# A change to a kernel

A Trainium2 kernel in Tile for eight cores. Each change is traced through the code before it is run; then its result is given, and at the end why.

## The inputs

From the reference program:

~~~python
D_MODEL = 1024
BATCH = 1
SEQ = 256
DEPTH = 2
PLE_DIM = 256
MIX_WIDTH = D_MODEL
RET_HEAD_DIM = 128
RET_HEADS = (MIX_WIDTH // 2) // RET_HEAD_DIM
RET_WIDTH = RET_HEADS * RET_HEAD_DIM
MOBA_HEAD_DIM = 128
MOBA_HEADS = (MIX_WIDTH - RET_WIDTH) // MOBA_HEAD_DIM
MOBA_WIDTH = MOBA_HEADS * MOBA_HEAD_DIM
SPLIT_SIZES = [RET_WIDTH] * 4 + [MOBA_WIDTH] * 4
IN_WIDTH = sum(SPLIT_SIZES)
RET_CHUNK = 128
MOBA_BLOCK = 256
MOBA_TOPK = 3
MOBA_Q_CHUNK = 64
N_BUCKETS = 32
MAX_DISTANCE = 2048
ROPE_THETA = 10000.0
EPS = 1e-6
NEG_INF = -1e30
kernel_name = "hymba_retention_moba_hybrid"
_drawn_inputs = setup_float32
def setup_float32(seed: int = 0) -> dict:
    key = jax.random.key(0)
    ks = jax.random.split(key, 12)
    f = jnp.float32
    nrm = jax.random.normal
    return {
        "x": nrm(ks[0], (BATCH, SEQ, D_MODEL), f),
        "p": nrm(ks[1], (DEPTH, BATCH, SEQ, PLE_DIM), f),
        "norm_g": 1.0 + 0.02 * nrm(ks[2], (DEPTH, D_MODEL), f),
        "w_in": nrm(ks[3], (DEPTH, D_MODEL, IN_WIDTH), f) * D_MODEL ** -0.5,
        "ret_norm_g": 1.0 + 0.02 * nrm(ks[4], (DEPTH, RET_WIDTH), f),
        "q_norm_g": 1.0 + 0.02 * nrm(ks[5], (DEPTH, MOBA_HEAD_DIM), f),
        "k_norm_g": 1.0 + 0.02 * nrm(ks[6], (DEPTH, MOBA_HEAD_DIM), f),
        "rel_bias": 0.5 * nrm(ks[7], (N_BUCKETS, MOBA_HEADS), f),
        "w_out": nrm(ks[8], (DEPTH, MIX_WIDTH, D_MODEL), f) * MIX_WIDTH ** -0.5,
        "w_ple": nrm(ks[9], (DEPTH, PLE_DIM, D_MODEL), f) * PLE_DIM ** -0.5,
        "ple_norm_g": 1.0 + 0.02 * nrm(ks[10], (DEPTH, D_MODEL), f),
        "w_ple_gate": nrm(ks[11], (DEPTH, D_MODEL, D_MODEL), f) * D_MODEL ** -0.5,
    }
def setup_float32(seed=0):
    import zlib
    import numpy as np
    out = dict(_drawn_inputs(seed))
    spreads = {}
    factors = {'ret_norm_g': 5.927,
     'q_norm_g': 8.0,
     'k_norm_g': 8.0,
     'ple_norm_g': 4.621,
     'rel_bias': 5.015}
    for name, (base, spread) in spreads.items():
        noise = np.random.default_rng([zlib.crc32(name.encode()), seed]).standard_normal(out[name].shape)
        drawn = base * np.exp(spread * noise) if base else spread * noise
        out[name] = __import__('jax').numpy.asarray(drawn.astype(out[name].dtype))
    for name, factor in factors.items():
        out[name] = (out[name] * factor).astype(out[name].dtype)
    return out
def setup_inputs():
    return {k: jnp.asarray(v).astype(jnp.bfloat16) for k, v in setup_float32(0).items()}
~~~

## The kernel

This version passes the check below. Lines that stand in the diff are not repeated here, as marked.

~~~python
import contextlib
import math
import ml_dtypes
import numpy as np
import concourse.bass as bass
# ... lines 6 to 11 stand in the diff
EPS = 1e-6
S = 256
ALL = ("core_a", "core_b", "hbm")
DM = 1024
def input_shard_spec():
    return {
        "w_in": (None, None, "core_a"),
        "rel_bias": (None, ("core_b", "hbm")),
        "ret_norm_g": (None, ("core_b", "hbm")),
        "w_out": (None, None, ALL),
        "w_ple_gate": (None, None, ALL),
# ... lines 23 to 30 stand in the diff
    half = 64
    inv = (10000.0 ** (-np.arange(half, dtype=np.float32) / half)).astype(np.float32)
    ang = pos[:, None] * inv[None, :]
# ... lines 34 to 71 stand in the diff
    for k in range(384):
        dist = 255 - k
        if dist < 0:
            oh[32, k] = 1.0
        elif dist < 16:
            oh[dist, k] = 1.0
        else:
            v = np.float32(np.log(np.float32(dist) / np.float32(16))) / np.float32(math.log(2048 / 16)) * np.float32(16)
            oh[min(31, 16 + int(v)), k] = 1.0
    return oh
def kernel(tc, ins, outs):
    nc = tc.nc
    out = outs[0]
    x, p, w_in = ins["x"], ins["p"], ins["w_in"]
    v, a, g, pe, sp = nc.vector, nc.scalar, nc.gpsimd, nc.tensor, nc.sync
    tabs_d = nc.inline_tensor(core_tables().reshape(8 * 128, F_TAB), name="core_tabs")
    oh_d = nc.inline_tensor(bucket_onehot().astype(ml_dtypes.bfloat16), name="bucket_oh")
    id_d = nc.inline_tensor(np.eye(128).astype(ml_dtypes.bfloat16), name="ident_c")
    idf_d = nc.inline_tensor(np.eye(128).astype(np.float32), name="identf_c")
    pid = sp.partition_id()
    hoff = (pid % 4) * 128
    with contextlib.ExitStack() as st:
        cp = st.enter_context(tc.sbuf_pool(name="const", bufs=1))
        wk = st.enter_context(tc.sbuf_pool(name="work", bufs=2))
        dr = st.enter_context(tc.tile_pool(name="dram", bufs=1, space=bass.MemoryType.DRAM))
        ps = st.enter_context(tc.psum_pool(name="ps", bufs=2))
        def T(shape, dt, name):
            return cp.tile(shape, dt, name=name)
# ... lines 100 to 106 stand in the diff
        wo = [T([128, 8, 128], BF, f"wo{l}") for l in range(2)]
        wg = [T([128, 8, 128], BF, f"wg{l}") for l in range(2)]
        wpl = T([128, 2, 2, 128], BF, "wpl")
        tab = T([128, F_TAB], F32, "tab")
        ident = T([128, 128], BF, "ident")
# ... lines 112 to 122 stand in the diff
            src = w_in[l].rearrange("(k q) (j c) -> q k j c", q=128, j=4)
# ... lines 124 to 165 stand in the diff
            D["os", l, t] = T([128, 128], BF, f"os{l}{t}")
            D["oA", l, t] = T([128, 8, 128], BF, f"oA{l}{t}")
            D["x1s", l, t] = T([128, 128], BF, f"x1s{l}{t}")
            D["x1A", l, t] = T([128, 8, 128], BF, f"x1A{l}{t}")
            D["r1s", l, t] = T([1, 128], F32, f"r1s{l}{t}")
            D["r1A", l, t] = T([8, 128], F32, f"r1A{l}{t}")
            D["x2s", l, t] = T([128, 128], BF, f"x2s{l}{t}")
            D["x2A", l, t] = T([128, 8, 128], BF, f"x2A{l}{t}")
# ... lines 174 to 181 stand in the diff
        def gather(name, l, t, rows=False):
            o, i = D[name + "A", l, t], D[name + "s", l, t]
            sem = sems.pop(0)
# ... lines 185 to 198 stand in the diff
                if k % 2 == 0:
# ... lines 200 to 242 stand in the diff
                    tp = P([128, 256], "tr", "tpp", BF)
# ... lines 244 to 331 stand in the diff
                v.tensor_tensor_reduce(
                    qkr[:, h * 128:(h + 1) * 128], ra[:, h * 128:(h + 1) * 128],
                    rbt[:, h].rearrange("p a c -> p (a c)"), sqk[:, h:h + 1], 0.0, OP.add, OP.add, junk[:, h:h + 1])
            tp = P([128, 2, 128], "tr", "tpqk", BF)
            for h in range(2):
                pe.transpose(tp[:, h, :], qkr[:, h * 128:(h + 1) * 128], ident[:])
            kq = qkT[l]
            a.copy(kq[:, :, t * 128:(t + 1) * 128], tp[:])
            n = 128 * (t + 1)
            sp_ = P([128, 256], "mm", "sps_")
            pe.matmul(sp_[:, 0:n], kq[:, 0, t * 128:(t + 1) * 128], kq[:, 1, 0:n], start=True, stop=True)
            ns = W([128, 256], F32, "ns")
            nmx = W([128, 1], F32, "nmx")
            v.tensor_tensor_reduce(ns[:, 0:n], sp_[:, 0:n], tb[:, 256 - n:256], -1.0, 3e38, OP.add, OP.min, nmx[:])
# ... lines 346 to 369 stand in the diff
            RT = W([128, 256], BF, "RT")
# ... lines 371 to 376 stand in the diff
            v.tensor_scalar(t1b[:], t1[:], tab[:, 9:10], None, OP.add)
            tp2 = P([128, 256], "tr", "tpe", BF)
            for kb in range(t + 1):
                pe.transpose(tp2[:, kb * 128:(kb + 1) * 128], E[:, kb * 128:(kb + 1) * 128], ident[:])
            ET = W([128, 256], BF, "ET")
            a.activation(ET[:, 0:n], tp2[:, 0:n], AF.Copy, scale=f_c)
            op_ = P([128, 128], "mm", "op_")
            for kb in range(t + 1):
                pe.matmul(op_[:], RT[:, kb * 128:(kb + 1) * 128], vb[l, kb][:], start=(kb == 0), stop=False)
            for kb in range(t + 1):
                pe.matmul(op_[:], ET[:, kb * 128:(kb + 1) * 128], vb[l, kb][:], start=False, stop=(kb == t))
# ... lines 388 to 407 stand in the diff
            v.tensor_tensor(x1s[:], yp[:], xres[l][t][:], OP.add)
# ... lines 409 to 485 stand in the diff
        stage_b(0, 0)
        emit_ple2()
        stage_c(0, 0)
# ... lines 489 to 495 stand in the diff
        stage_a(1, 0)
        stage_a(1, 1)
        stage_b(1, 0)
        stage_c(1, 0)
        stage_b(1, 1)
        stage_c(1, 1)
~~~

## The check

Each version is built for the chip and then run in the instruction-level simulator with its race detector on. The run must end, and the outputs must be finite and agree with the reference within bounds. A version can fail by a data race, a semaphore race, a deadlock, NaN or inf, wrong values, a read of memory that it has not written, or a refusal by the build. The simulator fills memory that was never written with NaN and refuses most reads of bytes that still belong to an earlier tile. Tile gives a tile its slot at its first write; tiles of one tag take their slots in the order in which the code first writes them, while other ready work may be reordered; a deadlock over slots is found when the kernel is built.

## Change 1, to the kernel above

~~~diff
--- before.py
+++ after.py
@@ -6,6 +6,7 @@
 from concourse import mybir
 BF = mybir.dt.bfloat16
 F32 = mybir.dt.float32
+I32 = mybir.dt.int32
 AF = mybir.ActivationFunctionType
 OP = mybir.AluOpType
 GROUPS = [list(range(8))]
@@ -23,8 +24,8 @@
         "w_ple": (None, None, ALL),
         "ple_norm_g": (None, ALL),
     }
-NCOL = 16
-F_TAB = NCOL + 128 + 512
+NCOL = 24
+F_TAB = NCOL + 128 + 256
 def core_tables():
     tab = np.zeros((8, 128, F_TAB), np.float32)
     pos = np.arange(S, dtype=np.float32)
@@ -34,38 +35,37 @@
     cos = np.cos(ang).astype(np.float32)
     sin = np.sin(ang).astype(np.float32)
     tri = (np.arange(128)[:, None] <= np.arange(128)[None, :]).astype(np.float32)
+    rd = math.sqrt(128.0)
+    i = np.arange(128)
     for c in range(8):
         moba = c >= 4
         f = 1.0 if moba else 0.0
         log_g = math.log1p(-(2.0 ** (-5.0 - (c % 4))))
-        i = np.arange(128)
         for t in range(2):
             n = t * 128 + i
             if moba:
-                tab[c, :, 0 + t] = -0.5 * math.log(128.0)
-                tab[c, :, 2 + t] = 0.0
+                tab[c, :, 2 * t] = EPS * rd
+                tab[c, :, 2 * t + 1] = EPS * rd
             else:
-                tab[c, :, 0 + t] = n * log_g
-                tab[c, :, 2 + t] = -n * log_g - 0.5 * math.log(128.0)
+                tab[c, :, 2 * t] = rd * np.exp(-2.0 * n * log_g)
+                tab[c, :, 2 * t + 1] = rd * np.exp(2.0 * n * log_g)
         tab[c, :, 4] = f
         tab[c, :, 5] = 1.0 - f
-        tab[c, :, 6] = f / 128.0
-        tab[c, :, 7] = f * EPS + (1.0 - f)
+        tab[c, :, 6] = f * rd / 128.0
+        tab[c, :, 7] = 0.5 * f
         tab[c, :, 8] = (1.0 - f) / 128.0
         tab[c, :, 9] = (1.0 - f) * EPS
         tab[c, :, 10] = -(1.0 - f) / 128.0
         tab[c, :, 11] = np.where(i < 32, f, 1.0)
-        tab[c, :, 12] = EPS
+        tab[c, :, 12] = 0.5 * (1.0 - f)
+        for j in range(4):
+            tab[c, :, 16 + j] = (i % 4 == j)
         tab[c, :, NCOL:NCOL + 128] = (1.0 - f) * tri
         for t in range(2):
-            o = NCOL + 128 + t * 256
+            o = NCOL + 128 + t * 128
             if not moba:
-                cc = cos[t * 128:(t + 1) * 128]
-                ss = sin[t * 128:(t + 1) * 128]
-                tab[c, :, o:o + 64] = cc
-                tab[c, :, o + 64:o + 128] = cc
-                tab[c, :, o + 128:o + 192] = -ss
-                tab[c, :, o + 192:o + 256] = ss
+                tab[c, :, o:o + 64] = cos[t * 128:(t + 1) * 128]
+                tab[c, :, o + 64:o + 128] = sin[t * 128:(t + 1) * 128]
     return tab
 def bucket_onehot():
     oh = np.zeros((33, 384), np.float32)
@@ -100,7 +100,27 @@
         def W(shape, dt, name, bufs=None):
             return wk.tile(shape, dt, name=name) if bufs is None else wk.tile(shape, dt, name=name, bufs=bufs)
         def P(shape, tag, name, dt=F32):
-            return ps.tile(shape, dt, tag=tag, name=name)
+            return ps.tile(shape, dt, tag=tag, name=name, bufs={"xp": 1, "y": 1}.get(tag, 2))
+        def rsqrt(arg, n, tag, iters=2):
+            y = W([128, n], F32, tag + "y0")
+            v.tensor_scalar(y[:].bitcast(I32), arg.bitcast(I32), -0.5, float(0x5F375A86), OP.mult, OP.add)
+            sgn = 1.0
+            for it in range(iters):
+                t_ = W([128, n], F32, f"{tag}t{it}")
+                if n == 1:
+                    v.scalar_tensor_tensor(t_[:], y[:], arg, y[:], OP.mult, OP.mult)
+                else:
+                    v.tensor_tensor(t_[:], y[:], y[:], OP.mult)
+                    v.tensor_tensor(t_[:], t_[:], arg, OP.mult)
+                y2 = W([128, n], F32, f"{tag}y{it + 1}")
+                if it == 0:
+                    v.tensor_scalar(t_[:], t_[:], -0.5, 1.5, OP.mult, OP.add)
+                    v.tensor_tensor(y2[:], t_[:], y[:], OP.mult)
+                else:
+                    v.tensor_scalar(t_[:], t_[:], -0.5, 1.5, OP.mult, OP.add)
+                    v.tensor_tensor(y2[:], t_[:], y[:], OP.mult)
+                y = y2
+            return y
         x_sb = [T([128, DM], BF, f"x_sb{t}") for t in range(2)]
         wqk = [[T([128, 4, 2, 128], BF, f"wqk{l}{h}") for h in range(2)] for l in range(2)]
         wvz = [[T([128, 4, 2, 128], BF, f"wvz{l}{h}") for h in range(2)] for l in range(2)]
@@ -112,11 +132,11 @@
         identf = T([128, 128], F32, "identf")
         oh = T([33, 384], BF, "oh")
         rb = T([33, 1], BF, "rb")
-        vrow = T([18, 128], BF, "vrow")
+        vrow = T([16, 128], BF, "vrow")
         grow = T([1, 128], BF, "grow")
         gqk = T([128, 2, 2, 128], BF, "gqk")
         rg = T([128, 2, 128], BF, "rg")
-        plb = T([128, 128], BF, "plb")
+        plb = T([128, 2, 128], BF, "plb")
         xo = T([128, 2, 128], BF, "xo")
         p_sb = T([128, 2, 2, 256], BF, "p_sb")
         def load_win(l, dst, j0, eng):
@@ -124,42 +144,41 @@
             for h in range(2):
                 for j in range(2):
                     eng.dma_start(out=dst[l][h][:, :, j, :], in_=src[:, 4 * h:4 * h + 4, j0 + j, bass.ds(hoff, 128)])
-        def load_sq(l):
+        def load_wo(l):
             sp.dma_start(out=wo[l][:], in_=ins["w_out"][l].rearrange("(k q) c -> q k c", q=128))
+        def load_wg(l):
             sp.dma_start(out=wg[l][:], in_=ins["w_ple_gate"][l].rearrange("(k q) c -> q k c", q=128))
         a.dma_start(out=ident[:], in_=id_d[:, :])
+        a.dma_start(out=vrow[:], in_=ins["norm_g"][:, :].rearrange("l (k c) -> (l k) c", c=128))
         sp.dma_start(out=x_sb[0][:], in_=x[0, 0:128, :])
+        load_win(0, wqk, 0, sp)
+        a.dma_start(out=rb[0:32, :], in_=ins["rel_bias"][:, :])
+        a.dma_start(out=oh[:], in_=oh_d[:, :])
+        v.memset(rb[32:33, :], -1e30)
+        sp.dma_start(out=tab[:], in_=tabs_d[bass.ds(pid * 128, 128), :])
         sp.dma_start(out=x_sb[1][:], in_=x[0, 128:256, :])
-        a.dma_start(out=vrow[0:16, :], in_=ins["norm_g"][:, :].rearrange("l (k c) -> (l k) c", c=128))
-        a.dma_start(out=vrow[16:18, :], in_=ins["ple_norm_g"][:, :])
-        v.memset(rb[32:33, :], -1e30)
-        load_win(0, wqk, 0, sp)
-        sp.dma_start(out=tab[:], in_=tabs_d[bass.ds(pid * 128, 128), :])
         a.dma_start(out=gqk[:, :, 0, :], in_=ins["q_norm_g"][:, :].partition_broadcast(128))
         a.dma_start(out=gqk[:, :, 1, :], in_=ins["k_norm_g"][:, :].partition_broadcast(128))
-        a.dma_start(out=rb[0:32, :], in_=ins["rel_bias"][:, :])
-        a.dma_start(out=oh[:], in_=oh_d[:, :])
         load_win(0, wvz, 2, sp)
         sp.dma_start(out=rg[:], in_=ins["ret_norm_g"][:, :].partition_broadcast(128))
         sp.dma_start(out=grow[:], in_=ins["norm_g"][1:2, bass.ds(pid * 128, 128)])
         sp.dma_start(out=xo[:], in_=x[0].rearrange("(t q) d -> q t d", t=2)[:, :, bass.ds(pid * 128, 128)])
-        sp.dma_start(out=wo[0][:], in_=ins["w_out"][0].rearrange("(k q) c -> q k c", q=128))
-        for l in range(2):
-            sp.dma_start(out=p_sb[:, l], in_=p[l, 0].rearrange("(t q) d -> q t d", t=2))
-            sp.dma_start(out=wpl[:, l], in_=ins["w_ple"][l].rearrange("(k q) c -> q k c", q=128))
-        sp.dma_start(out=wg[0][:], in_=ins["w_ple_gate"][0].rearrange("(k q) c -> q k c", q=128))
-        sp.dma_start(out=identf[:], in_=idf_d[:, :])
-        sp.dma_start(out=plb[:], in_=ins["ple_norm_g"][1:2, :].partition_broadcast(128))
+        load_wo(0)
+        def load_rest0():
+            for l in range(2):
+                sp.dma_start(out=p_sb[:, l], in_=p[l, 0].rearrange("(t q) d -> q t d", t=2))
+                sp.dma_start(out=wpl[:, l], in_=ins["w_ple"][l].rearrange("(k q) c -> q k c", q=128))
+            sp.dma_start(out=identf[:], in_=idf_d[:, :])
+            sp.dma_start(out=plb[:], in_=ins["ple_norm_g"][:, :].partition_broadcast(128))
+            load_wg(0)
+        load_rest0()
         f_c = tab[:, 4:5]
         nf_c = tab[:, 5:6]
-        eps_c = tab[:, 12:13]
         mask = tab[:, NCOL:NCOL + 128]
         ones = T([128, 128], BF, "ones")
         v.memset(ones[:], 1.0)
         onesf = T([8, 128], F32, "onesf")
         v.memset(onesf[:], 1.0)
-        epst = T([128, 1], F32, "epst")
-        v.memset(epst[:], EPS)
         LT = [(l, t) for l in range(2) for t in range(2)]
         D = {}
         for l, t in LT:
@@ -174,8 +193,8 @@
             if l == 0:
                 D["r2s", l, t] = T([1, 128], F32, f"r2s{l}{t}")
                 D["r2A", l, t] = T([8, 128], F32, f"r2A{l}{t}")
-        D["prs", 0, 0] = T([1, 512], F32, "prs")
-        D["prA", 0, 0] = T([8, 512], F32, "prA")
+        D["prs", 0, 0] = T([4, 128], F32, "prs")
+        D["prA", 0, 0] = T([32, 128], F32, "prA")
         outs_ = [d[:] for (n, _, _), d in D.items() if n.endswith("A")]
         cc = st.enter_context(tc.collective(replica_groups=GROUPS, shared_outs=outs_, sems=len(outs_)))
         sems = list(cc.sems)
@@ -185,14 +204,14 @@
             n = cc.remote_dma_broadcast_einops(
                 o[:], i[:], remote_sem=sem, repeat="R p f -> S (R p) f" if rows else "R p f -> S p R f")
             cc.wait_inc(sem, n, acquire=[o[:]])
-        gT = T([128, 18], F32, "gT")
-        tp = P([128, 18], "tr", "tpv", BF)
-        pe.transpose(tp[:], vrow[:], ident[0:18, 0:18])
+        gT = T([128, 16], F32, "gT")
+        tp = P([128, 16], "tr", "tpv", BF)
+        pe.transpose(tp[:], vrow[:], ident[0:16, 0:16])
         v.tensor_copy(gT[:], tp[:])
         xT = [T([128, 8, 128], BF, f"xT{t}") for t in range(2)]
         ssx = T([128, 2], F32, "ssx")
         jx = T([128, DM], BF, "jx")
-        for t in range(2):
+        def emit_xt(t):
             for k in range(8):
                 tp = P([128, 128], "tr", "tpx", BF)
                 pe.transpose(tp[:], x_sb[t][:, k * 128:(k + 1) * 128], ident[:])
@@ -200,43 +219,44 @@
                     v.tensor_scalar(xT[t][:, k, :], tp[:], gT[:, k:k + 1], None, OP.mult)
                 else:
                     a.activation(xT[t][:, k, :], tp[:], AF.Copy, scale=gT[:, k:k + 1])
-        for t in range(2):
             a.activation(jx[:], x_sb[t][:], AF.Square, accum_out=ssx[:, t:t + 1])
-        Ce = [[T([128, 256], F32, f"ce{l}{t}") for t in range(2)] for l in range(2)]
+        Ce = [[T([128, 2, 128], F32, f"ce{l}{t}") for t in range(2)] for l in range(2)]
+        def cs(t, i):
+            o = NCOL + 128 + t * 128 + i * 64
+            return tab[:, o:o + 64]
         def emit_ce(l, t):
-            o = NCOL + 128 + t * 256
             for h in range(2):
-                v.scalar_tensor_tensor(Ce[l][t][:, h * 128:(h + 1) * 128], gqk[:, l, h, :], f_c, tab[:, o:o + 128], OP.mult, OP.add)
-        emit_ce(0, 0)
-        emit_ce(0, 1)
+                v.scalar_tensor_tensor(
+                    Ce[l][t][:, h, :].rearrange("q (a c) -> q a c", a=2), gqk[:, l, h, :].rearrange("q (a c) -> q a c", a=2), f_c,
+                    cs(t, 0).unsqueeze(1).to_broadcast([128, 2, 64]), OP.mult, OP.add)
         tb = T([128, 256], F32, "tb")
         rbB = T([33, 128], BF, "rbB")
         bsb = T([128, 384], F32, "bsb")
-        v.tensor_scalar(rbB[:], rb[:, 0:1].to_broadcast([33, 128]), tab[0:33, 11:12], None, OP.mult)
-        bps = P([128, 384], "mm", "bps")
-        pe.matmul(bps[:], rbB[:], oh[:], start=True, stop=True)
-        a.copy(bsb[:], bps[:])
-        bdr = dr.tile([128 * 384], F32, name="bdr")
-        a.dma_start(out=bdr[:].rearrange("(p c) -> p c", p=128), in_=bsb[:])
-        a.dma_start(out=tb[:], in_=bdr[127:127 + 128 * 383].rearrange("(p c) -> p c", c=383)[:, 0:256])
+        def emit_bias():
+            v.tensor_scalar(rbB[:], rb[:, 0:1].to_broadcast([33, 128]), tab[0:33, 11:12], None, OP.mult)
+            for c0, c1 in ((0, 256), (256, 384)):
+                bps = P([128, c1 - c0], "mm", "bps")
+                pe.matmul(bps[:], rbB[:], oh[:, c0:c1], start=True, stop=True)
+                a.copy(bsb[:, c0:c1], bps[:])
+            bdr = dr.tile([128 * 384], F32, name="bdr")
+            a.dma_start(out=bdr[:].rearrange("(p c) -> p c", p=128), in_=bsb[:])
+            a.dma_start(out=tb[:], in_=bdr[127:127 + 128 * 383].rearrange("(p c) -> p c", c=383)[:, 0:256])
         Gn = T([128, 2, 128], F32, "Gn")
-        g.tensor_scalar(Gn[:], rg[:], nf_c, f_c, OP.mult, OP.add)
         xres = [[T([128, 128], F32, f"xres{l}{t}") for t in range(2)] for l in range(2)]
-        x2tok = [T([128, 128], F32, f"x2tok{t}") for t in range(2)]
-        eT = [T([128, 128], F32, f"eT{t}") for t in range(2)]
-        eg = [T([128, 128], F32, f"eg{t}") for t in range(2)]
-        etok = [T([128, 128], F32, f"etok{t}") for t in range(2)]
+        xe = [[T([128, 128], F32, f"xe{l}{t}") for t in range(2)] for l in range(2)]
+        e05 = [[T([128, 128], F32, f"e05{l}{t}") for t in range(2)] for l in range(2)]
         gown = T([128, 1], F32, "gown")
-        tpg = P([128, 1], "tr", "tpg", BF)
-        pe.transpose(tpg[:], grow[:], ident[0:1, 0:1])
-        v.tensor_copy(gown[:], tpg[:])
         def emit_own():
+            v.tensor_scalar(Gn[:], rg[:], tab[:, 12:13], tab[:, 7:8], OP.mult, OP.add)
+            tpg = P([128, 1], "tr", "tpg", BF)
+            pe.transpose(tpg[:], grow[:], ident[0:1, 0:1])
+            v.tensor_copy(gown[:], tpg[:])
             for t in range(2):
                 tp = P([128, 128], "tr", "tpo", BF)
                 pe.transpose(tp[:], xo[:, t, :], ident[:])
                 v.tensor_copy(xres[0][t][:], tp[:])
-        pps = {}
         pT = T([128, 2, 2, 256], BF, "pT")
+        pss = T([128, 4], F32, "pss")
         def emit_ple1():
             for l in range(2):
                 for t in range(2):
@@ -244,88 +264,63 @@
                     for k in range(2):
                         pe.transpose(tp[:, k * 128:(k + 1) * 128], p_sb[:, l, t, k * 128:(k + 1) * 128], ident[:])
                     v.tensor_copy(pT[:, l, :, t * 128:(t + 1) * 128], tp[:].rearrange("q (k c) -> q k c", k=2))
-            pq = T([128, 2, 256], BF, "pq")
+            jp = W([128, 128], BF, "jp", 1)
             for l in range(2):
-                pp = P([128, 256], "mm", "pp")
-                for k in range(2):
-                    pe.matmul(pp[:], wpl[:, l, k, :], pT[:, l, k, :], start=(k == 0), stop=(k == 1))
-                a.activation(pq[:, l, :], pp[:], AF.Square)
-                if l == 0:
-                    for t in range(2):
-                        v.tensor_copy(eT[t][:], pp[:, t * 128:(t + 1) * 128])
-            for t in range(2):
-                pp = P([128, 128], "mm", "pp2")
-                for k in range(2):
-                    pe.matmul(pp[:], pT[:, 1, k, t * 128:(t + 1) * 128], wpl[:, 1, k, :], start=(k == 0), stop=(k == 1))
-                v.tensor_copy(etok[t][:], pp[:])
-            prp = P([1, 512], "mm", "prp")
-            pe.matmul(prp[:], ones[:, 0:1], pq[:].rearrange("q l c -> q (l c)"), start=True, stop=True)
+                for t in range(2):
+                    pp = P([128, 128], "mm", "pp")
+                    for k in range(2):
+                        pe.matmul(pp[:], pT[:, l, k, t * 128:(t + 1) * 128], wpl[:, l, k, :], start=(k == 0), stop=(k == 1))
+                    a.activation(jp[:], pp[:], AF.Square, accum_out=pss[:, 2 * l + t:2 * l + t + 1])
+                    v.tensor_tensor(e05[l][t][:], pp[:], plb[:, l, :], OP.mult)
+            prp = P([4, 128], "tr", "prp")
+            pe.transpose(prp[:], pss[:], identf[:])
             v.tensor_copy(D["prs", 0, 0][:], prp[:])
             gather("pr", 0, 0, rows=True)
         def emit_ple2():
-            prA = D["prA", 0, 0]
-            rp = P([128, 256], "mm", "rpp")
-            pe.matmul(rp[:], onesf[:], prA[:, 0:256], start=True, stop=True)
-            l1 = W([128, 256], F32, "pl1", 1)
-            a.activation(l1[:], rp[:], AF.Ln, scale=1.0 / DM, bias=epst[:])
-            r1 = W([128, 256], F32, "pr1", 1)
-            a.activation(r1[:], l1[:], AF.Exp, scale=-0.5)
+            rt = P([128, 4], "mm", "rtp")
+            pe.matmul(rt[:], D["prA", 0, 0][:], tab[0:32, 16:20], start=True, stop=True)
+            wr = W([128, 4], F32, "wr", 1)
+            v.tensor_scalar(wr[:], rt[:], 4.0 / DM, 4.0 * EPS, OP.mult, OP.add)
+            r2 = rsqrt(wr[:], 4, "rp")
+            for l in range(2):
+                for t in range(2):
+                    g.tensor_scalar(e05[l][t][:], e05[l][t][:], r2[:, 2 * l + t:2 * l + t + 1], None, OP.mult)
             for t in range(2):
-                v.scalar_tensor_tensor(eT[t][:], eT[t][:], gT[:, 16:17], r1[:, t * 128:(t + 1) * 128], OP.mult, OP.mult)
-                v.tensor_scalar(eg[t][:], eT[t][:], gown[:], None, OP.mult)
-            rt = P([128, 2], "mm", "rtp")
-            for t in range(2):
-                pe.matmul(rt[:, t:t + 1], prA[:, 256 + t * 128:384 + t * 128], onesf[:, 0:1], start=True, stop=True)
-            l2 = W([128, 2], F32, "pl2", 1)
-            a.activation(l2[:], rt[:], AF.Ln, scale=1.0 / DM, bias=epst[:])
-            r2 = W([128, 2], F32, "pr2", 1)
-            a.activation(r2[:], l2[:], AF.Exp, scale=-0.5)
-            for t in range(2):
-                v.scalar_tensor_tensor(etok[t][:], etok[t][:], r2[:, t:t + 1], plb[:], OP.mult, OP.mult)
+                g.tensor_tensor(xe[0][t][:], e05[0][t][:], xo[:, t, :], OP.add)
         qkT = [T([128, 2, 256], BF, f"qkT{l}") for l in range(2)]
         vb = {}
         def stage_a(l, t):
             src = xT[t] if l == 0 else D["x2A", 0, t]
-            qp = P([128, 256], "qk", "qkp")
-            for k in range(8):
-                pe.matmul(qp[:], src[:, k, :], wqk[l][k // 4][:, k % 4].rearrange("q j c -> q (j c)"), start=(k == 0), stop=(k == 7))
-            vz = P([128, 256], "vz", "vzp")
-            for k in range(8):
-                pe.matmul(vz[:], src[:, k, :], wvz[l][k // 4][:, k % 4].rearrange("q j c -> q (j c)"), start=(k == 0), stop=(k == 7))
+            pj = P([128, 512], "pj", "pj")
+            qp, vz = pj[:, 0:256], pj[:, 256:512]
+            for k in range(8):
+                pe.matmul(qp, src[:, k, :], wqk[l][k // 4][:, k % 4].rearrange("q j c -> q (j c)"), start=(k == 0), stop=(k == 7))
+            for k in range(8):
+                pe.matmul(vz, src[:, k, :], wvz[l][k // 4][:, k % 4].rearrange("q j c -> q (j c)"), start=(k == 0), stop=(k == 7))
             if l == 0:
                 ss = ssx[:, t:t + 1]
             else:
                 sst = P([128, 1], "mm", "sst")
                 pe.matmul(sst[:], D["r2A", 0, t][:], onesf[:, 0:1], start=True, stop=True)
                 ss = sst[:]
-            lss = W([128, 1], F32, "lss")
-            a.activation(lss[:], ss, AF.Ln, scale=1.0 / DM, bias=epst[:])
-            r = W([128, 1], F32, "r")
-            a.activation(r[:], lss[:], AF.Exp, scale=-0.5)
-            ar = W([128, 1], F32, "ar")
-            v.scalar_tensor_tensor(ar[:], r[:], tab[:, 6:7], r[:], OP.mult, OP.mult)
-            lrq = W([128, 2], F32, "lrq")
-            v.scalar_tensor_tensor(lrq[:], lss[:].to_broadcast([128, 2]), -0.5, tab[:, t:t + 3:2], OP.mult, OP.add)
-            nr = W([128, 1], F32, "nr")
-            v.tensor_scalar(nr[:], r[:], -1.0, None, OP.mult)
+            w = W([128, 1], F32, "w")
+            v.tensor_scalar(w[:], ss, 1.0 / DM, EPS, OP.mult, OP.add)
+            wB = W([128, 2], F32, "wB")
+            v.tensor_scalar(wB[:], tab[:, 2 * t:2 * t + 2], w[:], None, OP.mult)
             ssqk = W([128, 2], F32, "ssqk")
             jk = W([128, 128], BF, "jk")
             for h in range(2):
                 a.activation(jk[:], qp[:, h * 128:(h + 1) * 128], AF.Square, accum_out=ssqk[:, h:h + 1])
-            L = W([128, 2], F32, "L")
-            a.activation(L[:], ssqk[:], AF.Ln, scale=ar[:], bias=tab[:, 7:8])
-            sqk = W([128, 2], F32, "sqk")
-            for h in range(2):
-                a.activation(sqk[:, h:h + 1], L[:, h:h + 1], AF.Exp, scale=-0.5, bias=lrq[:, h:h + 1])
             ra = W([128, 256], F32, "ra")
-            v.tensor_tensor(ra[:], qp[:], Ce[l][t][:], OP.mult)
+            v.tensor_tensor(ra[:], qp, Ce[l][t][:].rearrange("q h c -> q (h c)"), OP.mult)
             rbt = W([128, 2, 2, 64], F32, "rbt")
-            so = NCOL + 128 + t * 256 + 128
-            qv = qp[:].rearrange("p (a h c) -> p a h c", a=2, h=2)
-            for h in range(2):
-                v.tensor_tensor(
-                    rbt[:, :, h, :], qv[:, :, 1 - h, :],
-                    tab[:, so + 64 * h:so + 64 * h + 64].unsqueeze(1).to_broadcast([128, 2, 64]), OP.mult)
+            qv = qp.rearrange("p (a h c) -> p a h c", a=2, h=2)
+            sn = cs(t, 1).unsqueeze(1).to_broadcast([128, 2, 64])
+            v.scalar_tensor_tensor(rbt[:, :, 0, :], qv[:, :, 1, :], -1.0, sn, OP.mult, OP.mult)
+            v.tensor_tensor(rbt[:, :, 1, :], qv[:, :, 0, :], sn, OP.mult)
+            arg = W([128, 2], F32, "arg")
+            v.scalar_tensor_tensor(arg[:], ssqk[:], tab[:, 6:7], wB[:], OP.mult, OP.add)
+            sqk = rsqrt(arg[:], 2, "sq")
             qkr = W([128, 256], BF, "qkr")
             junk = W([128, 2], F32, "junk")
             for h in range(2):
@@ -346,24 +341,6 @@
             E = W([128, 256], BF, "E")
             rs = W([128, 1], F32, "rs")
             a.activation(E[:, 0:n], ns[:, 0:n], AF.Exp, scale=-1.0, bias=nmx[:], accum_out=rs[:])
-            vs = W([128, 128], F32, "vs")
-            sv = W([128, 1], F32, "sv")
-            a.activation(vs[:], vz[:, 0:128], AF.Copy, scale=r[:], accum_out=sv[:])
-            nm = W([128, 1], F32, "nm")
-            g.tensor_scalar(nm[:], sv[:], tab[:, 10:11], None, OP.mult)
-            vbt = T([128, 128], BF, f"vb{l}{t}")
-            g.tensor_scalar(vbt[:], vs[:], nm[:], None, OP.add)
-            vb[l, t] = vbt
-            ez = W([128, 128], F32, "ez")
-            a.activation(ez[:], vz[:, 128:256], AF.Exp, scale=nr[:])
-            zr = W([128, 128], F32, "zr")
-            v.scalar_tensor_tensor(zr[:], vz[:, 128:256], r[:], Gn[:, l, :], OP.mult, OP.mult)
-            ez1 = W([128, 128], F32, "ez1")
-            g.tensor_scalar(ez1[:], ez[:], 1.0, None, OP.add)
-            rz = W([128, 128], F32, "rz")
-            v.reciprocal(rz[:], ez1[:])
-            zg = W([128, 128], F32, "zg")
-            g.tensor_tensor(zg[:], zr[:], rz[:], OP.mult)
             rp = P([128, 256], "mm", "rp")
             for kb in range(t + 1):
                 pe.matmul(rp[:, kb * 128:(kb + 1) * 128], kq[:, 1, kb * 128:(kb + 1) * 128], kq[:, 0, t * 128:(t + 1) * 128], start=True, stop=True)
@@ -371,6 +348,23 @@
             v.tensor_tensor(RT[:, t * 128:n], rp[:, t * 128:n], mask, OP.mult)
             if t:
                 a.activation(RT[:, 0:128], rp[:, 0:128], AF.Copy, scale=nf_c)
+            r = rsqrt(w[:], 1, "r")
+            vs = W([128, 128], F32, "vs")
+            sv = W([128, 1], F32, "sv")
+            a.activation(vs[:], vz[:, 0:128], AF.Copy, scale=r[:], accum_out=sv[:])
+            nm = W([128, 1], F32, "nm")
+            v.tensor_scalar(nm[:], sv[:], tab[:, 10:11], None, OP.mult)
+            vbt = T([128, 128], BF, f"vb{l}{t}")
+            v.tensor_scalar(vbt[:], vs[:], nm[:], None, OP.add)
+            vb[l, t] = vbt
+            rh = W([128, 1], F32, "rh")
+            v.tensor_scalar(rh[:], r[:], 0.5, None, OP.mult)
+            th = W([128, 128], F32, "th")
+            a.activation(th[:], vz[:, 128:256], AF.Tanh, scale=rh[:])
+            zr = W([128, 128], F32, "zr")
+            v.scalar_tensor_tensor(zr[:], vz[:, 128:256], r[:], Gn[:, l, :], OP.mult, OP.mult)
+            zg = W([128, 128], F32, "zg")
+            v.scalar_tensor_tensor(zg[:], th[:], 1.0, zr[:], OP.add, OP.mult)
             t1 = W([128, 1], F32, "t1")
             v.scalar_tensor_tensor(t1[:], rs[:], f_c, rs[:], OP.mult, OP.mult)
             t1b = W([128, 1], F32, "t1b")
@@ -388,20 +382,19 @@
             so_ = W([128, 1], F32, "so_")
             jo = W([128, 128], BF, "jo")
             a.activation(jo[:], op_[:], AF.Square, accum_out=so_[:])
-            Lo = W([128, 1], F32, "Lo")
-            a.activation(Lo[:], so_[:], AF.Ln, scale=tab[:, 8:9], bias=t1b[:])
-            sc = W([128, 1], F32, "sc")
-            a.activation(sc[:], Lo[:], AF.Exp, scale=-0.5)
+            ao = W([128, 1], F32, "ao")
+            v.scalar_tensor_tensor(ao[:], so_[:], tab[:, 8:9], t1b[:], OP.mult, OP.add)
+            sc = rsqrt(ao[:], 1, "so")
             o = W([128, 128], BF, "o")
             v.scalar_tensor_tensor(o[:], op_[:], sc[:], zg[:], OP.mult, OP.mult)
             tp3 = P([128, 128], "tr", "tp3", BF)
             pe.transpose(tp3[:], o[:], ident[:])
             v.tensor_copy(D["os", l, t][:], tp3[:])
             gather("o", l, t)
-        x1f, x1g = {}, {}
+        base = {}
         def stage_b(l, t):
             oA = D["oA", l, t]
-            yp = P([128, 128], "qk", "yp")
+            yp = P([128, 128], "y", "yp")
             for k in range(8):
                 pe.matmul(yp[:], wo[l][:, k, :], oA[:, k, :], start=(k == 0), stop=(k == 7))
             x1s = D["x1s", l, t]
@@ -409,77 +402,65 @@
             gather("x1", l, t)
             sq = W([128, 128], BF, "sq")
             a.activation(sq[:], x1s[:], AF.Square)
-            rp = P([1, 128], "vz", "r1p")
+            rp = P([1, 128], "mm", "r1p")
             pe.matmul(rp[:], ones[:, 0:1], sq[:], start=True, stop=True)
             v.tensor_copy(D["r1s", l, t][:], rp[:])
             gather("r1", l, t, rows=True)
-            x1 = W([128, 128], F32, "x1f")
-            if l == 0:
-                v.tensor_tensor(x1[:], yp[:], xres[l][t][:], OP.add)
-                xg = W([128, 128], F32, "x1g")
-                v.tensor_scalar(xg[:], x1[:], gown[:], None, OP.mult)
-                x1g[t] = xg
-            else:
-                y2 = P([128, 128], "qk", "y2")
-                for k in range(8):
-                    pe.matmul(y2[:], oA[:, k, :], wo[l][:, k, :], start=(k == 0), stop=(k == 7))
-                v.tensor_tensor(x1[:], y2[:], x2tok[t][:], OP.add)
-            x1f[l, t] = x1
+            y2 = P([128, 128], "y", "y2")
+            for k in range(8):
+                pe.matmul(y2[:], oA[:, k, :], wo[l][:, k, :], start=(k == 0), stop=(k == 7))
+            bs = W([128, 128], F32, "base")
+            v.tensor_tensor(bs[:], y2[:], xe[l][t][:], OP.add)
+            base[l, t] = bs
         def stage_c(l, t):
             xA, rA = D["x1A", l, t], D["r1A", l, t]
-            gp = P([128, 128], "vz", "gp")
-            for k in range(8):
-                if l == 0:
-                    pe.matmul(gp[:], wg[l][:, k, :], xA[:, k, :], start=(k == 0), stop=(k == 7))
-                else:
-                    pe.matmul(gp[:], xA[:, k, :], wg[l][:, k, :], start=(k == 0), stop=(k == 7))
-            m = 128 if l == 0 else 1
-            rp = P([128, m], "mm", "r1b")
+            bs = base[l, t]
             if l == 0:
-                pe.matmul(rp[:], onesf[:], rA[:], start=True, stop=True)
-            else:
-                pe.matmul(rp[:], rA[:], onesf[:, 0:1], start=True, stop=True)
-            l1 = W([128, m], F32, f"cl{l}")
-            a.activation(l1[:], rp[:], AF.Ln, scale=1.0 / DM, bias=epst[:])
-            r1 = W([128, m], F32, f"cr{l}")
-            a.activation(r1[:], l1[:], AF.Exp, scale=-0.5)
-            ex = W([128, 128], F32, "ex")
-            if l == 0:
-                gr = W([128, 128], F32, "gr")
-                v.tensor_tensor(gr[:], gp[:], r1[:], OP.mult)
-                a.activation(ex[:], gr[:], AF.Exp, scale=-1.0)
-            else:
-                nr = W([128, 1], F32, "cnr")
-                v.tensor_scalar(nr[:], r1[:], -1.0, None, OP.mult)
-                a.activation(ex[:], gp[:], AF.Exp, scale=nr[:])
-            e1 = W([128, 128], F32, "e1")
-            v.tensor_scalar(e1[:], ex[:], 1.0, None, OP.add)
-            sg = W([128, 128], F32, "sg")
-            v.reciprocal(sg[:], e1[:])
-            u = W([128, 128], F32, "u")
+                xp = P([128, 128], "xp", "xp")
+                pe.matmul(xp[:], bs[:], identf[:], start=True, stop=False)
+            rp = P([128, 1], "mm", "r1b")
+            pe.matmul(rp[:], rA[:], onesf[:, 0:1], start=True, stop=True)
+            w1 = W([128, 1], F32, "w1")
+            v.tensor_scalar(w1[:], rp[:], 4.0 / DM, 4.0 * EPS, OP.mult, OP.add)
+            r1 = rsqrt(w1[:], 1, "r1")
+            gp = P([128, 128], "y", "gp")
+            for k in range(8):
+                pe.matmul(gp[:], xA[:, k, :], wg[l][:, k, :], start=(k == 0), stop=(k == 7))
+            tg = W([128, 128], F32, "tg")
+            a.activation(tg[:], gp[:], AF.Tanh, scale=r1[:])
             x2s = D["x2s", l, t]
             if l == 0:
-                v.tensor_tensor(u[:], sg[:], eg[t][:], OP.mult)
-                v.tensor_tensor(x2s[:], u[:], x1g[t][:], OP.add)
+                u = W([128, 128], BF, "u")
+                v.tensor_tensor(u[:], tg[:], e05[l][t][:], OP.mult)
+                pe.matmul(xp[:], u[:], ident[:], start=False, stop=True)
+                v.tensor_scalar(x2s[:], xp[:], gown[:], None, OP.mult)
                 gather("x2", l, t)
-                u2 = W([128, 128], F32, "u2")
-                v.tensor_tensor(u2[:], sg[:], eT[t][:], OP.mult)
-                v.tensor_tensor(xres[1][t][:], u2[:], x1f[l, t][:], OP.add)
                 sq = W([128, 128], BF, "sq2")
-                a.activation(sq[:], xres[1][t][:], AF.Square)
+                a.activation(sq[:], xp[:], AF.Square)
                 rp2 = P([1, 128], "mm", "r2p")
                 pe.matmul(rp2[:], ones[:, 0:1], sq[:], start=True, stop=True)
                 v.tensor_copy(D["r2s", l, t][:], rp2[:])
                 gather("r2", l, t, rows=True)
+                uf = W([128, 128], F32, "uf")
+                g.tensor_tensor(uf[:], tg[:], e05[l][t][:], OP.mult)
+                x2t = W([128, 128], F32, "x2t")
+                g.tensor_tensor(x2t[:], uf[:], bs[:], OP.add)
                 tpx = P([128, 128], "tr", "tpx2")
-                pe.transpose(tpx[:], xres[1][t][:], identf[:])
-                a.copy(x2tok[t][:], tpx[:])
+                pe.transpose(tpx[:], x2t[:], identf[:])
+                a.copy(xres[1][t][:], tpx[:])
+                g.tensor_tensor(xe[1][t][:], x2t[:], e05[1][t][:], OP.add)
             else:
-                v.tensor_tensor(u[:], sg[:], etok[t][:], OP.mult)
-                v.tensor_tensor(x2s[:], u[:], x1f[l, t][:], OP.add)
+                u = W([128, 128], F32, "u1")
+                v.tensor_tensor(u[:], tg[:], e05[l][t][:], OP.mult)
+                v.tensor_tensor(x2s[:], u[:], bs[:], OP.add)
                 gather("x2", l, t)
                 sp.dma_start(out=out[0, t * 128:(t + 1) * 128, :], in_=D["x2A", l, t][:].rearrange("q r f -> q (r f)"))
+        emit_xt(0)
+        emit_bias()
+        emit_ce(0, 0)
         stage_a(0, 0)
+        emit_xt(1)
+        emit_ce(0, 1)
         stage_a(0, 1)
         emit_own()
         emit_ple1()
@@ -489,7 +470,8 @@
         stage_b(0, 1)
         load_win(1, wqk, 0, sp)
         load_win(1, wvz, 2, sp)
-        load_sq(1)
+        load_wo(1)
+        load_wg(1)
         emit_ce(1, 0)
         emit_ce(1, 1)
         stage_c(0, 1)
~~~

### Trace

1. The diff, hunk by hunk.
 - Lines 6–71: adds `I32`; `NCOL` goes from 16 to 24 and `F_TAB` to 408; table columns 0–12 are redefined, 16–19 become an `i % 4` selector, cos and sin take 64 columns each per t.
 - Lines 100–122: per-tag PSUM `bufs`, helper `rsqrt`, `vrow` of 16 rows, `plb` for both layers.
 - Lines 124–181: loads reordered and split; `epst` and `eps_c` dropped; `prs` [4,128], `prA` [32,128].
 - Lines 185–242: `gT` of 16 columns; `emit_xt`, `emit_bias`, `emit_ce`; new `xe` and `e05`; the writes of `Gn` and `gown` move into `emit_own`.
 - Lines 244–331: `emit_ple1`, `emit_ple2` and the projection half of `stage_a` are rewritten; `qp` and `vz` share tile `pj`.
 - Lines 346–407: the v/z part moves after the scores; Tanh and `rsqrt` replace Exp and Ln.
 - Lines 409–495: `stage_b` and `stage_c` are rewritten around `base`, `xe` and `xp`; the call order starts with `emit_xt(0)`.

2. PSUM banks. Tags are now "tr" 2, "mm" 2, "pj" 2, "y" 1, "xp" 1, in all 8 banks. `pj` is 512 fp32, which is 2048 bytes, exactly one bank; the others are smaller. Does the second group damage the first in `pj`? The `vz` group opens with `start=True` after the `qp` group has ended. The Trainium skill's PSUM page says the first matmul of a group clears the `has_written` bits and not the data, so finished `qp` columns survive. Closed by the k loop of `qp` standing wholly before that of `vz`.

3. The `xp` accumulation. `pe.matmul(xp[:], bs[:], identf[:], start=True, stop=False)` opens the group, `pe.matmul(xp[:], u[:], ident[:], start=False, stop=True)` ends it. Does anything in between clear its bits? `rp` is on "mm" and `gp` on "y", both other banks. The group stays intact and yields base transposed plus u transposed.

4. `rsqrt` by value. Seed `-0.5 * bits + 0x5F375A86`: fp32 rounding of a number near 1.6e9 moves it by at most a few tens of units in the last place of y, harmless. Two Newton steps with `1.5 - 0.5*a*y*y` follow. Arguments are positive: `w` is mean square plus EPS; `arg` for a retention core is `rd*exp(∓2n log_g)*w`, for a MoBA core `ssqk*rd/128 + EPS*rd*w`. The retention q and k factors multiply to 1/rd as the old logs did. No numerical fault.

5. Halved gate. `Gn` is to hold `0.5*(1-f)*rg + 0.5*f`; `zg = (th + 1)*zr` with `th = tanh(0.5*r*z)` is silu times the gain. In `emit_ple2`, `rsqrt` of four times the mean square gives half the inverse root, so `e05` is e/2 and `base + tanh*e05` is x1 plus sigmoid times e. The algebra agrees.

6. The small gather. `prs` is `pss` transposed, four rows; the gather with `rows=True` lays row 4R+p, so `prA` has 32 rows, and `tab[0:32,16:20]` picks rows with i mod 4 equal to j. Output [128,4], column 2l+t. Shapes agree.

7. Writers of `Gn`. Allocation: `Gn = T([128, 2, 128], F32, "Gn")`. The old line `g.tensor_scalar(Gn[:], rg[:], nf_c, f_c, ...)` ran at top level, ahead of every stage. It is removed. The sole new write is `v.tensor_scalar(Gn[:], rg[:], tab[:, 12:13], tab[:, 7:8], OP.mult, OP.add)`, inside `def emit_own():`. The read is in `stage_a`: `v.scalar_tensor_tensor(zr[:], vz[:, 128:256], r[:], Gn[:, l, :], OP.mult, OP.mult)`.

 Is `emit_own` called before the first `stage_a`? The call list is `emit_xt(0)`, `emit_bias()`, `emit_ce(0, 0)`, `stage_a(0, 0)`, `emit_xt(1)`, `emit_ce(0, 1)`, `stage_a(0, 1)`, then `emit_own()`. So `stage_a(0, 0)` and `stage_a(0, 1)` both read `Gn[:, 0, :]` before the write is traced. Dependencies come from the order in which accesses are traced: the write in `emit_own` is a write after those reads and is held behind them, not the other way round. No `Gn` bytes exist at that read; the DMA into `rg` fills another tile.

8. Writers of `xe`. `stage_b(0, 0)` reads it: `v.tensor_tensor(bs[:], y2[:], xe[l][t][:], OP.add)` with l = t = 0. The writes are `g.tensor_tensor(xe[0][t][:], e05[0][t][:], xo[:, t, :], OP.add)` in `emit_ple2`, and `xe[1][t]` in `stage_c`. Unchanged lines 486 to 488 are `stage_b(0, 0)`, `emit_ple2()`, `stage_c(0, 0)`. The hunk headers confirm that they stay: old 409–485 becomes new 402–466, and the next hunk begins at new 470, leaving three unchanged lines. So `xe[0][0]` is also read ahead of its first write. In the old code `stage_b(0, 0)` read nothing from `emit_ple2`; `eT`, `eg` and `etok` were first used in `stage_c`. `xe[0][1]` is fine, as `stage_b(0, 1)` comes after; `xe[1][0]` and `xe[1][1]` are written in `stage_c(0, t)` before `stage_b(1, t)`.

9. Other moved names. `gown`: written in `emit_own`, first read in `stage_c(0, 0)`, later. `Ce[0][0]`, `Ce[0][1]`: each `emit_ce` precedes its `stage_a`. `Ce[1]` is filled before `stage_a(1, 0)`. `xT[t]` and `ssx` column t come from `emit_xt(t)` before `stage_a(0, t)`. `tb`: `emit_bias` runs before `stage_a(0, 0)`. `xres[0]`: `emit_own` precedes `stage_b(0, 0)`. `e05`: scaled in `emit_ple2` before `stage_c(0, 0)`. `identf` and `plb`: loaded in `load_rest0()`, ahead of all stages. Only `Gn` and `xe[0][0]` break the order.

10. Engine legality of new operands. GpSimd takes `e05`, `r2`, `xe`, `xo`, `tg`, `uf`, `x2t`, `bs`: all SBUF. `nm` and `vbt` move to VectorE. VectorE instructions with a PSUM input have one tensor from PSUM each; the rest are SBUF. Nothing for the build to reject here.

11. Slots of `base`: two buffers. `stage_b(1, 0)` takes the third, after `stage_c(0, 0)` has finished with the first in the traced order, so no cycle arises there.

12. Weighing. `Gn` in `stage_a(0, 0)` is met first, on every schedule, since no earlier write is traced; `xe[0][0]` in `stage_b(0, 0)` is the second, equally certain. Both tiles would carry never-written bytes, NaN if a slot were given. How the builder treats a tile read before its first write, and so before it has a slot, is not shown; a stall at slot allocation is a lesser possibility. The forecast is a read of memory never written, first on `Gn`.

Verdict before the run: it reads memory that it has not written, or goes out of bounds (chance of passing: 3 in 100).

### Result

The version read memory that it had not written, or went out of bounds.

~~~text
concourse.bass_interp.WorkerFailure: Worker process crashed during simulation: 1 (exit code 1), 2 (exit code 1), 3 (exit code 1), 4 (exit code 1), 5 (exit code 1), 6 (exit code 1), 7 (exit code 1), 8 (exit code 1)
Worker 1 raised RuntimeError: Attempt to read data for sbuf tensor Gn_223 (id: 85) accessed memory that's uninitialized
(The other workers' errors are in this exception's `raised`, and on stderr.)
~~~

## Trying a fix

Step 7 found it: worker 1 names `Gn_223` (id 85), whose sole write `emit_own` now holds, after `stage_a(0, 0)` reads it. Step 8 gives the same slip for `xe[0][0]`. The repair must trace both writes before those reads.

~~~diff
--- before.py
+++ after.py
@@ -243,4 +243,5 @@
             a.dma_start(out=tb[:], in_=bdr[127:127 + 128 * 383].rearrange("(p c) -> p c", c=383)[:, 0:256])
         Gn = T([128, 2, 128], F32, "Gn")
+        v.tensor_scalar(Gn[:], rg[:], tab[:, 12:13], tab[:, 7:8], OP.mult, OP.add)
         xres = [[T([128, 128], F32, f"xres{l}{t}") for t in range(2)] for l in range(2)]
         xe = [[T([128, 128], F32, f"xe{l}{t}") for t in range(2)] for l in range(2)]
@@ -248,5 +249,4 @@
         gown = T([128, 1], F32, "gown")
         def emit_own():
-            v.tensor_scalar(Gn[:], rg[:], tab[:, 12:13], tab[:, 7:8], OP.mult, OP.add)
             tpg = P([128, 1], "tr", "tpg", BF)
             pe.transpose(tpg[:], grow[:], ident[0:1, 0:1])
@@ -465,6 +465,6 @@
         emit_own()
         emit_ple1()
+        emit_ple2()
         stage_b(0, 0)
-        emit_ple2()
         stage_c(0, 0)
         stage_b(0, 1)
~~~

`rg` and `tab` are loaded before the moved `Gn` write, and `emit_ple1` supplies `prs`, `prA` and `e05` before `emit_ple2`. The swap changes neither the order of the gathers nor any tile count. The PSUM tags still fill 8 banks. What remains is a fault that the early stop hid, such as the integer seed of `rsqrt`, a mixed-dtype GpSimd operand or accuracy; the arithmetic of the trace makes a pass likely. Chance of passing: 83 in 100.

The patched version passed the check.

The run confirms that the patched version passes; it was not run on a chip. The patch cures the fault by tracing both writes before their readers. No run tested the `emit_ple2()` swap alone, so that hunk rests on the code. It gives up two placements in the changed version: the `Gn` write after the layer-0 `stage_a` calls, and `stage_b(0, 0)` traced ahead of the work that reads the small gather.

## Why change 1 failed

The deciding rule is how Tile orders accesses: dependencies follow the order in which accesses are traced, so a later write waits behind the reads and cannot feed them. Before the change, the top-level `g.tensor_scalar(Gn[:], rg[:], nf_c, f_c, OP.mult, OP.add)` protected these reads.

A chip would be harmed too: the layer-0 gate would be multiplied by whatever bytes SBUF held, giving wrong values.

The trace in hindsight. Step 7 decided it. Step 8 found a second fault of the same kind; the patched version no longer has it, though no run reported it. Step 2's bank count, step 6's 32 rows and step 7's call order also hold. Step 1 is false in one detail: it says that table columns 0–12 are redefined, but columns 4, 5 and 8 to 11 keep their formulas, and only 0 to 3, 6, 7 and 12 change. The verdict does not rest on it. The doubt in step 12, a stall at slot allocation, is settled: the kernel was built and the read failed in simulation.

To carry over. When a tile's first write moves into a helper function, or a helper gains a read of a tile, compare the place where the writing helper is called with the first traced read of the tile.
